# A change to a kernel

A Trainium2 kernel in raw Bass. Each change is traced through the code before it is run; then its result is given, and at the end why.

## The inputs

From the reference program:

~~~python
D_MODEL = 1024
BATCH = 1
SEQ = 256
DEPTH = 2
RET_HEADS = 4
RET_DK = 128
RET_DV = 128
GDN_HEADS = 4
GDN_DK = 128
GDN_DV = 128
CONV_K = 4
CHUNK = 64
ROPE_BASE = 10000.0
N_BRANCH = 2
BRANCH_W = 512
D_FF = 2816
N_EXPERTS = 8
TOP_K = 2
MOE_BLOCK = 256
EPS = 1e-6
N_DENSE = (DEPTH + 1) // 2
N_MOE = DEPTH // 2
RET_QK_W = RET_HEADS * RET_DK
RET_V_W = RET_HEADS * RET_DV
GDN_QK_W = GDN_HEADS * GDN_DK
GDN_V_W = GDN_HEADS * GDN_DV
CONV_CH = 2 * GDN_QK_W + GDN_V_W
IN_SPLITS = (RET_QK_W, RET_QK_W, RET_V_W, RET_V_W, CONV_CH, GDN_V_W, GDN_HEADS, GDN_HEADS, D_MODEL, D_MODEL)
IN_COLS = sum(IN_SPLITS)
kernel_name = 'hybrid_retention_gdn_moe_block'
_drawn_inputs = setup_inputs
def setup_inputs(seed: int = 0) -> dict:
    key = jax.random.key(seed)
    ks = jax.random.split(key, 20)
    f32 = jnp.float32
    def nrm(k, shape, fan_in):
        return jax.random.normal(k, shape, f32) * (fan_in ** -0.5)
    def gain(k, shape):
        return 1.0 + 0.02 * jax.random.normal(k, shape, f32)
    x = jax.random.normal(ks[0], (BATCH, SEQ, D_MODEL), f32)
    norm_mix = gain(ks[1], (DEPTH, D_MODEL))
    w_in = nrm(ks[2], (DEPTH, D_MODEL, IN_COLS), D_MODEL)
    conv_w = nrm(ks[3], (DEPTH, CONV_K, CONV_CH), CONV_K)
    a_log = jnp.log(jax.random.uniform(ks[4], (DEPTH, GDN_HEADS), f32, minval=1.0, maxval=16.0))
    dt = jnp.exp(jax.random.uniform(ks[5], (DEPTH, GDN_HEADS), f32, minval=math.log(1e-3), maxval=math.log(1e-1)))
    dt_bias = dt + jnp.log(-jnp.expm1(-dt))
    gdn_norm = gain(ks[6], (DEPTH, GDN_DV))
    w_branch = nrm(ks[7], (DEPTH, N_BRANCH, BRANCH_W, D_MODEL), BRANCH_W)
    w_out = nrm(ks[8], (DEPTH, D_MODEL, D_MODEL), D_MODEL)
    norm_ffn = gain(ks[9], (DEPTH, D_MODEL))
    dense_w_gate = nrm(ks[10], (N_DENSE, D_MODEL, D_FF), D_MODEL)
    dense_w_up = nrm(ks[11], (N_DENSE, D_MODEL, D_FF), D_MODEL)
    dense_w_down = nrm(ks[12], (N_DENSE, D_FF, D_MODEL), D_FF)
    router = nrm(ks[13], (N_MOE, D_MODEL, N_EXPERTS), D_MODEL)
    moe_w_gate = nrm(ks[14], (N_MOE, N_EXPERTS, D_MODEL, D_FF), D_MODEL)
    moe_w_up = nrm(ks[15], (N_MOE, N_EXPERTS, D_MODEL, D_FF), D_MODEL)
    moe_w_down = nrm(ks[16], (N_MOE, N_EXPERTS, D_FF, D_MODEL), D_FF)
    final_norm = gain(ks[17], (D_MODEL,))
    return {'x': x, 'norm_mix': norm_mix, 'w_in': w_in, 'conv_w': conv_w, 'a_log': a_log, 'dt_bias': dt_bias,
            'gdn_norm': gdn_norm, 'w_branch': w_branch, 'w_out': w_out, 'norm_ffn': norm_ffn,
            'dense_w_gate': dense_w_gate, 'dense_w_up': dense_w_up, 'dense_w_down': dense_w_down,
            'router': router, 'moe_w_gate': moe_w_gate, 'moe_w_up': moe_w_up, 'moe_w_down': moe_w_down,
            'final_norm': final_norm}
def setup_inputs(seed=0):
    import zlib
    import numpy as np
    out = dict(_drawn_inputs(seed))
    spreads = {}
    factors = {}
    for name, (base, spread) in spreads.items():
        noise = np.random.default_rng([zlib.crc32(name.encode()), seed]).standard_normal(out[name].shape)
        drawn = base * np.exp(spread * noise) if base else spread * noise
        out[name] = __import__('jax').numpy.asarray(drawn.astype(out[name].dtype))
    for name, factor in factors.items():
        out[name] = (out[name] * factor).astype(out[name].dtype)
    return out
~~~

## The kernel

This version passes the check below. Parts that the changes do not touch are left out, as marked.

~~~python
import math
from contextlib import ExitStack
import numpy as np
import concourse.bass as bass
from concourse import mybir
DM = 1024
SEQ = 256
DEPTH = 2
H = 4
DH = 128
CONV_K = 4
DFF = 2816
NEXP = 8
EPS = 1e-6
IN_COLS = 6152
P = 128
NT = SEQ // P
KD = DM // P
TH = NT * H
COL_RQ, COL_RK, COL_RV, COL_RG, COL_CONV, COL_GZ, COL_AB, COL_GATE = 0, 512, 1024, 1536, 2048, 3584, 4096, 4104
UNIT = 2048
SLOTS = 11
FF_CHUNK = 256
NCHUNK = DFF // FF_CHUNK
PASS_UNITS = 3 * NCHUNK
assert PASS_UNITS % SLOTS == 0
CONV_GROUPS = 3
FILL_GROUPS = [COL_RQ, COL_RK, COL_RV, COL_RG, COL_GZ]
GATE_GROUPS = 4
MIX_UNITS = 2 * (CONV_GROUPS + len(FILL_GROUPS) + GATE_GROUPS) + 4 + 4
LAYER0_UNITS = MIX_UNITS + PASS_UNITS
STATIC_UNITS = LAYER0_UNITS + MIX_UNITS
LEVELS = [1, 2, 4, 8, 16, 32, 64]
C_ID, C_ONE, C_TRI, C_MASK = 0, 128, 256, 384
C_ROT = C_MASK + 128 * len(LEVELS)
C_DEC = C_ROT + NT * 256
C_LOW = C_DEC + H * 256
# ... lines 38 to 44 stand in the diff
    i = np.arange(P)[None, :]
    c[:, C_ID:C_ID + P] = (i == j)
    c[:, C_ONE:C_ONE + P] = 1.0
    c[:, C_TRI:C_TRI + P] = (j <= i)
# ... lines 49 to 67 left out
    c[:, C_LOW:C_LOW + NEXP * NEXP] = (e[None, :] < e[:, None]).reshape(1, -1)
    c[:, C_IOTA:C_IOTA + P] = i
    return c
def build(nc, x, norm_mix, w_in, conv_w, a_log, dt_bias, gdn_norm, w_branch, w_out, norm_ffn,
# ... lines 72 to 77 stand in the diff
    ctx = ExitStack()
    with ctx:
        def sb(name, *shape):
            return ctx.enter_context(nc.sbuf_tensor(name, [P, *shape], f32))
        def sem(name):
            return ctx.enter_context(nc.semaphore(name))
# ... lines 84 to 89 stand in the diff
        par = sb("par", P)
        wab = sb("wab", DEPTH, KD, 8)
        wrt = sb("wrt", KD, NEXP)
# ... lines 93 to 98 stand in the diff
        work = sb("work", 4, TH * P)
        attnT = sb("attnT", TH, P)
        prod = qkvT[:, 8:12, :].rearrange("p a b -> p (a b)").rearrange("p (a b) -> p a b", b=P)
        umask = sb("umask", TH, P)
        rT = sb("rT", 2, H, SEQ)
        rv = sb("rv", NT, H * DH)
        rgs = sb("rgs", NT, H * DH)
        gzs = sb("gzs", NT, H * DH)
        st0 = umask[:, :, :].rearrange("p a b -> p (a b)").rearrange("p (h n) -> p h n", h=H)
# ... lines 108 to 133 stand in the diff
        at = [0]
        def small(n):
            at[0] += n
# ... lines 137 to 140 left out
        gx, nx, e1, den, s1, s2, poly, sp = (small(TH) for _ in range(8))
# ... lines 142 to 147 left out
        rqsq = small(TH)
        logit, rank, sel = small(NT * NEXP), small(NT * NEXP), small(NT * NEXP)
        gw = small(NT * NEXP)
# ... lines 151 to 158 stand in the diff
        ps = [ctx.enter_context(nc.psum_tensor(f"ps{n}", [P, 512], f32)) for n in range(8)]
        def quad(ap, n=4):
            return ap.rearrange("p (a b) -> p a b", a=n)
        def over(ap, n):
            return ap.unsqueeze(2).to_broadcast([P, ap.shape[1], n])
# ... lines 164 to 179 left out
        S = {name: sem("s_" + name) for name in PER_LAYER}
        N_CONST = 11
        s_const = sem("s_const")
        s_fnorm = sem("s_fnorm")
        s_zero = sem("s_zero")
        s_par_ps = sem("s_par_ps")
        s_par = sem("s_par")
        s_ea = sem("s_ea")
        unit_used = sem("unit_used")
        loaded = [sem(f"loaded{n}") for n in range(SLOTS)]
        dve_chain = sem("dve_chain")
        pool_chain = sem("pool_chain")
        ffn_th = sem("ffn_th")
        ffn_a1 = sem("ffn_a1")
        ffn_act = sem("ffn_act")
        ffn_drained = sem("ffn_drained")
        gcur_ready = sem("gcur_ready")
        pcur_ready = sem("pcur_ready")
# ... lines 198 to 210 stand in the diff
        router_ps = sem("router_ps")
        router_e = sem("router_e")
        router_in = sem("router_in")
        s_fin_ss = sem("s_fin_ss")
        s_fin_rs = sem("s_fin_rs")
        s_final = sem("s_final")
        s_out = sem("s_out")
        def upto(layer, name, k):
            assert 0 <= k < PER_LAYER[name], (name, k)
            return layer * PER_LAYER[name] + k + 1
        def unit(i):
            return ring[:, i % SLOTS, :]
# ... lines 223 to 242 left out
        def pass_order():
            o = []
            for c in range(NCHUNK):
                o += [("gate", c), ("up", c)]
# ... lines 247 to 252 stand in the diff
                return wd(cols).rearrange("(j p) n -> p j n", p=P)
            return (wg if kind == "gate" else wu)(cols).rearrange("(k p) n -> p k n", p=P)
        block = ctx.enter_context(nc.Block())
        @block.sync
        def _(sp):
            for dst, src in [
# ... lines 259 to 266 left out
                    (alog[:, :], a_log.rearrange("(o l) n -> o (l n)", o=1).to_broadcast([P, DEPTH * H])),
                    (dtb[:, :], dt_bias.rearrange("(o l) n -> o (l n)", o=1).to_broadcast([P, DEPTH * H])),
                    (gnorm[:, :, :].rearrange("p l n -> p (l n)"),
# ... lines 270 to 277 stand in the diff
            for layer in range(DEPTH):
                for src in mixer_units(layer):
                    load(i, src)
# ... lines 281 to 287 left out
            def expert_round(rnd):
                with sp.Fori(0, NEXP) as e:
                    for j, (kind, c) in enumerate(pass_order()):
# ... lines 291 to 299 stand in the diff
                expert_round(1)
            for t in range(NT):
                sp.wait_ge(s_final, t + 1)
                sp.dma_start(out[0, t * P:(t + 1) * P, :], hs[:, t, :]).then_inc(s_out, 16)
            sp.wait_ge(s_out, 16 * NT)
        @block.tensor
        def _(pe):
            mm = nc.tensor.matmul
            used = [0]
            def arrived(i):
                pe.wait_ge(loaded[i % SLOTS], 16 * (i // SLOTS + 1))
            def w(layer, name, k):
                pe.wait_ge(S[name], upto(layer, name, k))
# ... lines 313 to 320 left out
            def proj_block(layer, i, t, bank):
# ... lines 322 to 324 left out
                for k in range(KD):
                    m = mm(ps[bank][:, :], hnT[:, k, t * P:(t + 1) * P], block_of(i + k // 4)[:, k % 4, :],
                           start=(k == 0), stop=(k == KD - 1))
                    if t == 1 and k in (3, 7):
                        m.then_inc(unit_used, 1)
                    elif k == KD - 1:
                        m.then_inc(S["proj_first"], 1)
            def mixer(layer, base):
# ... lines 333 to 528 left out
                for r in range(2):
# ... lines 530 to 532 left out
                    for n in range(2):
# ... lines 534 to 540 left out
                        last.then_inc(unit_used, 1)
# ... lines 542 to 549 left out
                for n in range(4):
# ... lines 551 to 553 left out
                    for k in (2 * n, 2 * n + 1):
                        for t in range(NT):
                            for f in range(2):
                                last = mm(ps[4 + 2 * t + f][:, :], hnT[:, k, t * P:(t + 1) * P],
                                          v[:, k % 2, f * 512:(f + 1) * 512], start=(k == 0), stop=(k == KD - 1))
# ... lines 559 to 586 stand in the diff
                    for t in range(NT):
                        last = mm(ps[6 + k // 4][:, (k % 4) * P:(k % 4 + 1) * P], hs[:, t, k * P:(k + 1) * P],
                                  gsel[:, t, :], start=(t == 0), stop=(t == NT - 1))
                    if k % 4 == 3:
                        last.then_inc(xg_ps, 1)
                for t in range(NT):
                    last = nc.tensor.transpose(ps[1][:, t * P:(t + 1) * P], gsel[:, t, :], ident)
                last.then_inc(gt_ps, 1)
# ... lines 595 to 639 stand in the diff
                        last = mm(ps[4 - 2 * t + f][:, :], gselT[:, t, :], y_sb[:, f * 512:(f + 1) * 512],
# ... lines 641 to 653 stand in the diff
            norm_transposes(0, 1)
            w(0, "hnT_ready", 7)
            dense_pass(MIX_UNITS)
# ... lines 657 to 669 left out
            mm(ps[0][:, 2 * NEXP:3 * NEXP], ones, selm[:, NEXP:2 * NEXP], start=False, stop=True).then_inc(pos_ps, 1)
# ... lines 671 to 675 left out
        def _(act):
            go = nc.scalar.activation
            def w(layer, name, k):
                act.wait_ge(S[name], upto(layer, name, k))
            def scale_rows(layer, n):
                for t in range(NT):
                    w(layer, "rstd", n)
                    go(hs[:, t, :], h[:, t, :], ACT.Copy, scale=rs[:, t:t + 1]).then_inc(S["hs_ready"], 1)
            def mixer(layer, base):
# ... lines 685 to 687 left out
                go(tb, ps[6][:, 0:16].rearrange("p (t n) -> p t n", t=NT)[:, :, 4:8], ACT.Tanh,
                   scale=0.5).then_inc(S["gat_e"], 1)
                for g in range(CONV_GROUPS):
                    act.wait_ge(unit_used, base + 2 * g + 2)
                    for ct in range(4):
                        col = 32 + layer * 48 + 3 * 12 + 4 * g + ct
                        go(qkvT[:, 4 * g + ct, :], ps[2 * g + ct // 2][:, (ct % 2) * SEQ:(ct % 2 + 1) * SEQ],
                           ACT.Copy, scale=par[:, col:col + 1]).then_inc(S["tap0"], 1)
# ... lines 696 to 698 left out
                    go(th[:, :, :].rearrange("p a b -> p (a b)"),
                       qkvT[:, 4 * g:4 * g + 4, :].rearrange("p a b -> p (a b)"), ACT.Tanh,
                       scale=0.5).then_inc(S["th_conv"], 1)
# ... lines 702 to 711 left out
                def filler():
# ... lines 713 to 719 left out
                    else:
                        act.wait_ge(unit_used, base + 2 * CONV_GROUPS + 2 * g + 2)
                    if g == 2:
                        go(rv[:, t, :], ps[t][:, :], ACT.Copy).then_inc(S["rv_done"], 1)
                    else:
                        n = 2 * (g - 3) + t
                        w(layer, "rope_done" if g == 3 else "rg_done", 3 if g == 3 else t)
                        go(th[:, t, :], ps[t][:, :], ACT.Tanh, scale=0.5).then_inc(S["th_g"], 1)
                for lv in range(1, len(LEVELS)):
                    for t in range(NT):
# ... lines 730 to 733 left out
                        go(prod[:, 4 * t:4 * t + 4, :].rearrange("p a b -> p (a b)"), ps[2 + t][:, :],
                           ACT.Copy).then_inc(S["p_ready"], 1)
# ... lines 736 to 738 left out
                go(vnew[:, 0, :], ps[2][:, :], ACT.Copy).then_inc(S["vn_ready"], 1)
                w(layer, "rqT_ps", 0)
                go(rT[:, 0, 0:2, :], quad(ps[0][:, :], 2), ACT.Copy)
                go(rT[:, 0, 2:4, :], quad(ps[1][:, :], 2), ACT.Copy).then_inc(S["rqT_ready"], 1)
                w(layer, "st_ps", 0)
                go(state[:, :, :], quad(ps[3][:, :]), ACT.Copy).then_inc(S["st_ready"], 1)
                w(layer, "rkT_ps", 0)
                go(rT[:, 1, 0:2, :], quad(ps[4][:, :], 2), ACT.Copy)
                go(rT[:, 1, 2:4, :], quad(ps[5][:, :], 2), ACT.Copy).then_inc(S["rkT_ready"], 1)
                w(layer, "vn_ps", 1)
                go(vnew[:, 1, :], ps[4][:, :], ACT.Copy).then_inc(S["vn_ready"], 1)
                w(layer, "go_ps", 1)
                for g in range(GATE_GROUPS):
                    for t in range(NT):
                        if t == 0:
                            w(layer, "proj_first", 5 + g)
                        else:
                            act.wait_ge(unit_used, base + 2 * (CONV_GROUPS + len(FILL_GROUPS) + g) + 2)
                        go(gates[:, t, g * 512:(g + 1) * 512], ps[2 + t][:, :], ACT.Tanh,
                           scale=0.5).then_inc(S["gate_done"], 1)
                for r in range(2):
                    w(layer, "rt_ps", r)
                    go(rT[:, r, 0:2, :], quad(ps[4 + 2 * r][:, :], 2), ACT.Copy)
                    go(rT[:, r, 2:4, :], quad(ps[5 + 2 * r][:, :], 2), ACT.Copy).then_inc(S["rt_ready"], 1)
# ... lines 763 to 805 stand in the diff
            mixer(0, 0)
            scale_rows(0, 1)
# ... lines 808 to 816 stand in the diff
            with act.If(act.value_load(over_i[0:1, 0:1], min_val=0, max_val=1)):
                expert_round(1)
        @block.gpsimd
        def _(pool):
# ... lines 821 to 826 left out
            def w(layer, name, k):
                pool.wait_ge(S[name], upto(layer, name, k))
# ... lines 829 to 832 left out
            def mixer(layer, base):
                rstd(layer, 0)
                w(layer, "g_ready", 0)
                tt(einv, tiled(tri, TH), over(gcol, P), ALU.mult).then_inc(S["trig_ready"], 1)
# ... lines 837 to 844 left out
                tt(umask[:, :, :], tiled(ident, TH), over(cneg, P), ALU.mult).then_inc(S["diagc_ready"], 1)
# ... lines 846 to 871 left out
        def _(dve):
            V = nc.vector
            tt, tsc, stt = V.tensor_tensor, V.tensor_scalar, V.scalar_tensor_tensor
# ... lines 875 to 881 left out
            def w(layer, name, k):
                dve.wait_ge(S[name], upto(layer, name, k))
# ... lines 884 to 888 left out
            def norm(layer, n):
                sumsq(S["sumsq"])
                for m in range(4):
                    w(layer, "hT_ps", 4 * n + m)
                    col = 16 * n + layer * KD + 2 * m
                    sig(tt(hnT[:, 2 * m:2 * m + 2, :], quad(ps[m][:, :], 2), over(par[:, col:col + 2], SEQ),
                           ALU.mult), "hnT_ready")
            def mixer(layer, base):
# ... lines 897 to 923 left out
                for g in range(CONV_GROUPS):
                    for s in range(1, CONV_K):
                        for ct in range(4):
# ... lines 927 to 929 left out
                            col = 32 + layer * 48 + (3 - s) * 12 + n
# ... lines 931 to 995 left out
                def filler():
# ... lines 997 to 1001 left out
                    if g < 2:
# ... lines 1003 to 1009 left out
                        dst = rrot[:, g, t, :]
# ... lines 1011 to 1016 left out
                    else:
                        n = 2 * (g - 3) + t
                        w(layer, "th_g", n)
                        dst, name = (rgs, "rg_done") if g == 3 else (gzs, "gz_half")
# ... lines 1021 to 1076 left out
                dve.wait_ge(unit_used, base + MIX_UNITS - 6)
# ... lines 1078 to 1083 left out
                dve.wait_ge(unit_used, base + MIX_UNITS - 4)
# ... lines 1085 to 1091 left out
                    sig(tt(hs[:, t, :], gates[:, t, 0:DM], gates[:, t, DM:2 * DM], ALU.add), "m_ready")
                dve.wait_ge(unit_used, base + MIX_UNITS)
                for t in range(NT):
                    for f in range(2):
# ... lines 1096 to 1151 stand in the diff
                    for f in range(2):
                        c = slice(f * 512, (f + 1) * 512)
                        last = stt(h[:, t, c], ps[4 - 2 * t + f][:, :], gcur[:, t:t + 1], h[:, t, c],
                                   ALU.mult, ALU.add)
# ... lines 1156 to 1168 stand in the diff
            mixer(0, 0)
            norm(0, 1)
            dense_pass(MIX_UNITS)
# ... lines 1172 to 1186 left out
            tt(p0, tv[:, :, 1], tv[:, :, 0], ALU.subtract).then_inc(router_in, 1)
# ... lines 1188 to 1190 left out
            link(tt(p1, pd, p0, ALU.mult))
            link(tsc(sel, rank, 0.0, None, ALU.is_equal))
            link(tt(quad(gw, NT), quad(sel, NT), over(p0, NEXP), ALU.mult))
# ... lines 1194 to 1199 stand in the diff
            dve.wait_ge(pos_ps, 1)
            pv = quad(posm, NT)[:, :, 0:NEXP]
            link(tt(pv, quad(ps[0][:, 0:NT * NEXP], NT), quad(selm, NT), ALU.mult))
            tsc(posm, posm, -1.0, None, ALU.add).then_inc(moe_drained, 1)
# ... lines 1204 to 1206 left out
            V.tensor_copy(over_i[:, :], over_f).then_inc(over_ready, 1)
# ... lines 1208 to 1214 left out
            for t in range(NT):
                stt(hs[:, t, :], h[:, t, :], rs[:, t:t + 1], fnorm, ALU.mult, ALU.mult).then_inc(s_final, 1)
# ... lines 1217 to 1231 left out
~~~

## The check

Each version is built for the chip and then run in the instruction-level simulator with its race detector on. The run must end, and the outputs must be finite and agree with the reference within bounds. A version can fail by a data race, a semaphore race, a deadlock, NaN or inf, wrong values, a read of memory that it has not written, or a refusal by the build. The simulator fills memory that was never written with NaN and refuses most reads of bytes that still belong to an earlier tile.

## Change 1, to the kernel above

~~~diff
--- before.py
+++ after.py
@@ -38,7 +38,8 @@
 C_IOTA = C_LOW + NEXP * NEXP
 C_COLS = C_IOTA + P
 ROUNDS = 2
-NGATHER = NEXP + 1
+SPLITS = 3
+assert PASS_UNITS % SPLITS == 0
 def shape_constants():
     c = np.zeros((P, C_COLS), np.float32)
     j = np.arange(P)[:, None]
@@ -72,6 +73,7 @@
           dense_w_gate, dense_w_up, dense_w_down, router, moe_w_gate, moe_w_up, moe_w_down,
           final_norm, consts, out):
     f32 = mybir.dt.float32
+    f32r = mybir.dt.float32r
     ALU = mybir.AluOpType
     ACT = mybir.ActivationFunctionType
     AX = mybir.AxisListType
@@ -84,6 +86,7 @@
         ring = sb("ring", SLOTS, UNIT)
         h = sb("h", NT, DM)
         hs = sb("hs", NT, DM)
+        hnT_at = [nc.sbuf_base]
         hnT = sb("hnT", KD, SEQ)
         cst = sb("cst", C_COLS)
         rows = sb("rows", P)
@@ -93,6 +96,9 @@
         alog = sb("alog", DEPTH * H)
         dtb = sb("dtb", DEPTH * H)
         gnorm = sb("gnorm", DEPTH, DH)
+        sm = sb("sm", 640)
+        over_i = ctx.enter_context(nc.sbuf_tensor("over_i", [P, 1], mybir.dt.int32))
+        phase_base = (nc.sbuf_base + 31) // 32 * 32
         qkvT = sb("qkvT", 12, SEQ)
         th = sb("th", 2, 512)
         sq = sb("sq", 2, H, SEQ)
@@ -108,26 +114,44 @@
         st1 = sb("st1", H, P)
         bv = sb("bv", NT, H * DH)
         kdec = sb("kdec", H, DH)
-        sm = sb("sm", 640)
         decay, un, dinv, einv = (work[:, n, :].rearrange("p (a b) -> p a b", b=P) for n in range(4))
         vnew = work[:, 2, :].rearrange("p (t n) -> p t n", t=NT)
-        fnorm = work[:, 0, :]
         gates = work[:, :, :].rearrange("p a n -> p (a n)").rearrange("p (t n) -> p t n", t=NT)
         rrot = hs[:, :, :].rearrange("p a (b n) -> p a b n", b=NT)
         o_ret = sq[:, 0, :, :].rearrange("p a b -> p (a b)").rearrange("p (t n) -> p t n", t=NT)
         o_gdn = sq[:, 1, :, :].rearrange("p a b -> p (a b)").rearrange("p (t n) -> p t n", t=NT)
         state = sb("state", H, DH)
-        over_i = ctx.enter_context(nc.sbuf_tensor("over_i", [P, 1], mybir.dt.int32))
         rhs1 = prod[:, 0:4, :].rearrange("p a b -> p (a b)")
         qs_sb = prod[:, 4:8, :].rearrange("p a b -> p (a b)")
-        a1 = rT[:, :, :, :].rearrange("p a b c -> p (a b c)").rearrange("p (a n) -> p a n", n=512)
-        act_sb = a1[:, 2:4, :].rearrange("p a (j n) -> p a j n", j=2)
-        xgT = attnT
-        gsel = bv[:, 0, 0:NT * P].rearrange("p (t n) -> p t n", t=NT)
-        gselT = bv[:, 1, 0:NT * P].rearrange("p (t n) -> p t n", t=NT)
-        a_tok = rgs[:, 0, :].rearrange("p (b n) -> p b n", b=2)
-        actT = gzs[:, :, 0:2 * P].rearrange("p b (j n) -> p b j n", j=2)
-        y_sb = rv[:, :, :].rearrange("p a n -> p (a n)")
+        place = [phase_base]
+        def phase(name, dt, *shape, at=None):
+            if at is None:
+                at = place[0]
+                place[0] += 4 * int(np.prod(shape))
+            return nc.alloc_sbuf_tensor_at(name, [P, *shape], dt, offset=at)
+        w_hi = phase("w_hi", f32r, SPLITS, UNIT)
+        w_lo = phase("w_lo", f32r, SPLITS, UNIT)
+        th_f = phase("th_f", f32, 2, 2 * FF_CHUNK)
+        a1 = phase("a1", f32, 2, 2 * FF_CHUNK)
+        both = place[0]
+        x_hi = phase("x_hi", f32r, KD, SEQ)
+        x_lo = phase("x_lo", f32r, KD, SEQ)
+        dense_end = place[0]
+        place[0] = both
+        xg_hi = phase("xg_hi", f32r, KD, P)
+        xg_lo = phase("xg_lo", f32r, KD, P)
+        y_sb = phase("y_sb", f32, DM)
+        gsel = phase("gsel", f32, NT, P)
+        gselT = phase("gselT", f32, NT, P)
+        a_tok = phase("a_tok", f32, 2, FF_CHUNK)
+        assert max(dense_end, place[0]) <= nc.sbuf_usable_end
+        hn_at = hnT_at[0]
+        act_hi = phase("act_hi", f32r, 2, 2, SEQ, at=hn_at)
+        act_lo = phase("act_lo", f32r, 2, 2, SEQ, at=hn_at + 4 * 4 * SEQ)
+        actT_hi = phase("actT_hi", f32r, 2, 2, P, at=hn_at)
+        actT_lo = phase("actT_lo", f32r, 2, 2, P, at=hn_at + 4 * 4 * P)
+        fnorm_t = phase("fnorm_t", f32, DM, at=hn_at + 4 * 8 * P)
+        fnorm = fnorm_t[:, :]
         ident = cst[:, C_ID:C_ID + P]
         ones = cst[:, C_ONE:C_ONE + P]
         tri = cst[:, C_TRI:C_TRI + P]
@@ -151,8 +175,8 @@
         top = small(NT * 8)
         pd, p0, p1 = small(NT), small(NT), small(NT)
         gcur = small(NT)
-        posm = sm[:, at[0]:at[0] + NT * NGATHER]
-        at[0] += NT * NGATHER
+        posm = sm[:, at[0]:at[0] + NT * NEXP]
+        at[0] += NT * NEXP
         selm, pcur, cntm, over_f = small(NT * NEXP), small(NT), small(1), small(1)
         cmp1 = prod[:, 0, :].rearrange("p (t n) -> p t n", t=NT)
         cmp2 = prod[:, 1, :].rearrange("p (t n) -> p t n", t=NT)
@@ -198,13 +222,23 @@
         sel_ready = sem("sel_ready")
         pos_ps = sem("pos_ps")
         over_ready = sem("over_ready")
+        hi_ready = sem("hi_ready")
+        lo_ready = sem("lo_ready")
+        x_hi_ready = sem("x_hi_ready")
+        x_lo_ready = sem("x_lo_ready")
+        act_hi_ready = sem("act_hi_ready")
+        act_lo_ready = sem("act_lo_ready")
+        s_gain = sem("s_gain")
+        gained = sem("gained")
         g_built = sem("g_built")
         xg_ps = sem("xg_ps")
         gt_ps = sem("gt_ps")
-        xg_ready = sem("xg_ready")
+        xg_hi_ready = sem("xg_hi_ready")
+        xg_lo_ready = sem("xg_lo_ready")
         gt_ready = sem("gt_ready")
         aT_ps = sem("aT_ps")
-        aT_ready = sem("aT_ready")
+        aT_hi_ready = sem("aT_hi_ready")
+        aT_lo_ready = sem("aT_lo_ready")
         y_ready = sem("y_ready")
         sc_ps = sem("sc_ps")
         moe_drained = sem("moe_drained")
@@ -247,6 +281,8 @@
                 if c:
                     o.append(("down", c - 1))
             return o + [("down", NCHUNK - 1)]
+        def split_of(j):
+            return w_hi[:, j % SPLITS, :], w_lo[:, j % SPLITS, :]
         def pass_unit(wg, wu, wd, kind, c):
             cols = slice(c * FF_CHUNK, (c + 1) * FF_CHUNK)
             if kind == "down":
@@ -270,8 +306,11 @@
                      gdn_norm.rearrange("(o l) n -> o (l n)", o=1).to_broadcast([P, DEPTH * DH]))]:
                 sp.dma_start(dst, src).then_inc(s_const, 16)
             def load(i, src):
-                if i >= SLOTS:
-                    sp.wait_ge(unit_used, i - SLOTS + 1)
+                before = i - SLOTS
+                if MIX_UNITS <= before < LAYER0_UNITS:
+                    sp.wait_ge(lo_ready, before - MIX_UNITS + 1)
+                elif before >= 0:
+                    sp.wait_ge(unit_used, before + 1)
                 shape = unit(i).rearrange("p (k n) -> p k n", k=src.shape[1])
                 sp.dma_start(shape, src).then_inc(loaded[i % SLOTS], 16)
             i = 0
@@ -291,9 +330,10 @@
                         i = STATIC_UNITS + rnd * NEXP * PASS_UNITS + j
                         src = pass_unit(lambda s: moe_w_gate[0, e, :, s], lambda s: moe_w_up[0, e, :, s],
                                         lambda s: moe_w_down[0, e, s, :], kind, c)
-                        sp.wait_ge(unit_used, e * PASS_UNITS + (i - SLOTS + 1))
+                        sp.wait_ge(lo_ready, e * PASS_UNITS + ((1 + rnd * NEXP) * PASS_UNITS + j - SLOTS + 1))
                         shape = unit(i).rearrange("p (k n) -> p k n", k=src.shape[1])
                         sp.dma_start(shape, src).then_inc(loaded[i % SLOTS], 16)
+            sp.wait_ge(unit_used, STATIC_UNITS)
             expert_round(0)
             sp.wait_ge(over_ready, 1)
             with sp.If(sp.value_load(over_i[0:1, 0:1], min_val=0, max_val=1)):
@@ -559,28 +599,36 @@
                     last.then_inc(unit_used, 1)
                     i += 1
                 assert i == base + MIX_UNITS
+            def product(dst, xh, xl, yh, yl, start, stop):
+                mm(dst, xh, yh, start=start, stop=False)
+                mm(dst, xh, yl, start=False, stop=False)
+                return mm(dst, xl, yh, start=False, stop=stop)
             def dense_pass(base):
+                pe.wait_ge(x_lo_ready, 4)
                 for j, (kind, c) in enumerate(pass_order()):
-                    i = base + j
-                    arrived(i)
+                    pe.wait_ge(lo_ready, j + 1)
+                    wh, wl = split_of(j)
                     if kind == "down":
-                        pe.wait_ge(ffn_act, c + 1)
-                        v = unit(i).rearrange("p (j n) -> p j n", j=2)
+                        pe.wait_ge(act_lo_ready, c + 1)
+                        vh, vl = (v.rearrange("p (j n) -> p j n", j=2) for v in (wh, wl))
                         for jj in range(2):
                             for t in range(NT):
+                                tok = slice(t * P, (t + 1) * P)
                                 for f in range(2):
-                                    last = mm(ps[4 + 2 * t + f][:, :], act_sb[:, c % 2, jj, t * P:(t + 1) * P],
-                                              v[:, jj, f * 512:(f + 1) * 512],
-                                              start=(c == 0 and jj == 0), stop=(c == NCHUNK - 1 and jj == 1))
+                                    col = slice(f * 512, (f + 1) * 512)
+                                    last = product(ps[4 + 2 * t + f][:, :], act_hi[:, c % 2, jj, tok],
+                                                   act_lo[:, c % 2, jj, tok], vh[:, jj, col], vl[:, jj, col],
+                                                   c == 0 and jj == 0, c == NCHUNK - 1 and jj == 1)
                     else:
                         n = 2 * (c % 2) + (kind == "up")
                         if c >= 2:
                             pe.wait_ge(ffn_act, c - 1)
-                        v = unit(i).rearrange("p (k n) -> p k n", k=KD)
+                        vh, vl = (v.rearrange("p (k n) -> p k n", k=KD) for v in (wh, wl))
                         for jj in range(2):
+                            ff = slice(jj * P, (jj + 1) * P)
                             for k in range(KD):
-                                last = mm(ps[n][:, jj * SEQ:(jj + 1) * SEQ], v[:, k, jj * P:(jj + 1) * P],
-                                          hnT[:, k, :], start=(k == 0), stop=(k == KD - 1))
+                                last = product(ps[n][:, jj * SEQ:(jj + 1) * SEQ], vh[:, k, ff], vl[:, k, ff],
+                                               x_hi[:, k, :], x_lo[:, k, :], k == 0, k == KD - 1)
                     last.then_inc(unit_used, 1)
             def gather():
                 for k in range(KD):
@@ -595,45 +643,47 @@
             def transpose_act(q, c):
                 pe.wait_ge(ffn_act, q * NCHUNK + NCHUNK + c + 1)
                 if c >= 2:
-                    pe.wait_ge(aT_ready, q * NCHUNK + c - 1)
+                    pe.wait_ge(aT_lo_ready, q * NCHUNK + c - 1)
                 for jj in range(2):
                     last = nc.tensor.transpose(ps[6 + c % 2][:, jj * P:(jj + 1) * P],
                                                a_tok[:, c % 2, jj * P:(jj + 1) * P], ident)
                 last.then_inc(aT_ps, 1)
-            def expert_pass(rnd, e):
+            def expert_pass(rnd, e, final):
                 q = e + rnd * NEXP
-                g = e + rnd * NGATHER
-                pe.wait_ge(xg_ready, 2 * g + 2)
-                pe.wait_ge(gt_ready, g + 1)
+                pe.wait_ge(xg_lo_ready, 2 * q + 2)
+                pe.wait_ge(gt_ready, q + 1)
                 for j, (kind, c) in enumerate(pass_order()):
-                    i = STATIC_UNITS + rnd * NEXP * PASS_UNITS + j
                     if kind == "down" and c == NCHUNK - 1:
                         transpose_act(q, c)
-                    pe.wait_ge(loaded[i % SLOTS], e * (16 * PASS_UNITS // SLOTS) + 16 * (i // SLOTS + 1))
+                    pe.wait_ge(lo_ready, q * PASS_UNITS + PASS_UNITS + j + 1)
+                    wh, wl = split_of(j)
                     if kind == "down":
-                        pe.wait_ge(aT_ready, q * NCHUNK + c + 1)
+                        pe.wait_ge(aT_lo_ready, q * NCHUNK + c + 1)
                         if c == 0:
                             pe.wait_ge(moe_drained, q * 2 + 1)
-                        v = unit(i).rearrange("p (j n) -> p j n", j=2)
+                        vh, vl = (v.rearrange("p (j n) -> p j n", j=2) for v in (wh, wl))
                         for jj in range(2):
                             for f in range(2):
-                                last = mm(ps[4 + f][:, :], actT[:, c % 2, jj, :], v[:, jj, f * 512:(f + 1) * 512],
-                                          start=(c == 0 and jj == 0), stop=(c == NCHUNK - 1 and jj == 1))
+                                col = slice(f * 512, (f + 1) * 512)
+                                last = product(ps[4 + f][:, :], actT_hi[:, c % 2, jj, :], actT_lo[:, c % 2, jj, :],
+                                               vh[:, jj, col], vl[:, jj, col],
+                                               c == 0 and jj == 0, c == NCHUNK - 1 and jj == 1)
                     else:
                         n = 2 * (c % 2) + (kind == "up")
                         if kind == "gate":
                             pe.wait_ge(ffn_act, q * NCHUNK + NCHUNK + c - 1)
                             if c == 1:
                                 pe.wait_ge(moe_drained, q * 2 + 1)
-                        v = unit(i).rearrange("p (k n) -> p k n", k=KD)
+                        vh, vl = (v.rearrange("p (k n) -> p k n", k=KD) for v in (wh, wl))
                         for k in range(KD):
-                            last = mm(ps[n][:, 0:FF_CHUNK], xgT[:, k, :], v[:, k, :],
-                                      start=(k == 0), stop=(k == KD - 1))
+                            last = product(ps[n][:, 0:FF_CHUNK], xg_hi[:, k, :], xg_lo[:, k, :],
+                                           vh[:, k, :], vl[:, k, :], k == 0, k == KD - 1)
                     last.then_inc(unit_used, 1)
                     if kind == "gate" and c:
                         transpose_act(q, c - 1)
-                pe.wait_ge(g_built, g + 2)
-                gather()
+                if not final:
+                    pe.wait_ge(g_built, q + 2)
+                    gather()
                 pe.wait_ge(y_ready, q + 1)
                 for t in range(NT):
                     for f in range(2):
@@ -641,13 +691,12 @@
                                   start=True, stop=True)
                     last.then_inc(sc_ps, 1)
             def expert_round(rnd):
-                pe.wait_ge(g_built, rnd * NGATHER + 1)
-                if rnd:
-                    pe.wait_ge(xg_ready, 2 * NGATHER)
-                    pe.wait_ge(gt_ready, NGATHER)
+                pe.wait_ge(gained, 2)
+                pe.wait_ge(g_built, rnd * NEXP + 1)
                 gather()
-                with pe.Fori(0, NEXP) as e:
-                    expert_pass(rnd, e)
+                with pe.Fori(0, NEXP - 1) as e:
+                    expert_pass(rnd, e, False)
+                expert_pass(rnd, NEXP - 1, True)
             pe.wait_ge(s_const, 16 * N_CONST)
             nc.tensor.transpose(ps[7][:, 0:P], rows[:, :], ident).then_inc(s_par_ps, 1)
             mixer(0, 0)
@@ -763,43 +812,85 @@
                 for m in range(4):
                     w(layer, "mT_ps", m)
                     go(hnT[:, 2 * m:2 * m + 2, :], quad(ps[m][:, :], 2), ACT.Copy).then_inc(S["mT_ready"], 1)
+            def split_high(it, off, j, load_value):
+                act.wait_ge(loaded[(MIX_UNITS + j) % SLOTS], load_value)
+                act.wait_ge(unit_used, off + (j - SPLITS + 1))
+                go(split_of(j)[0], unit(MIX_UNITS + j), ACT.Copy).then_inc(hi_ready, 1)
+            def dense_load_value(j):
+                return 16 * ((MIX_UNITS + j) // SLOTS + 1)
+            def expert_load_value(q, j):
+                return q * (16 * PASS_UNITS // SLOTS) + 16 * ((STATIC_UNITS + j) // SLOTS + 1)
             def dense_pass(base):
-                order = pass_order()
-                for c in range(NCHUNK):
-                    act.wait_ge(unit_used, base + order.index(("gate", c)) + 1)
-                    if c >= 2:
-                        act.wait_ge(ffn_a1, c - 1)
-                    go(th[:, c % 2, :], ps[2 * (c % 2)][:, :], ACT.Tanh, scale=0.5).then_inc(ffn_th, 1)
+                for m in range(4):
+                    w(0, "hnT_ready", 4 + m)
+                    go(x_hi[:, 2 * m:2 * m + 2, :], hnT[:, 2 * m:2 * m + 2, :], ACT.Copy).then_inc(x_hi_ready, 1)
+                for j in range(SPLITS):
+                    split_high(0, base, j, dense_load_value(j))
+                for j, (kind, c) in enumerate(pass_order()):
+                    if kind == "gate":
+                        act.wait_ge(unit_used, base + j + 1)
+                        if c >= 2:
+                            act.wait_ge(ffn_a1, c - 1)
+                        go(th_f[:, c % 2, :], ps[2 * (c % 2)][:, :], ACT.Tanh, scale=0.5).then_inc(ffn_th, 1)
+                    elif kind == "up":
+                        act.wait_ge(ffn_act, c + 1)
+                        if c == 0:
+                            act.wait_ge(x_lo_ready, 4)
+                        if c >= 2:
+                            act.wait_ge(unit_used, base + pass_order().index(("down", c - 2)) + 1)
+                        go(act_hi[:, c % 2, :, :].rearrange("p j n -> p (j n)"), a1[:, c % 2, :],
+                           ACT.Copy).then_inc(act_hi_ready, 1)
+                    if j + SPLITS < PASS_UNITS:
+                        split_high(0, base, j + SPLITS, dense_load_value(j + SPLITS))
             def copy_actT(q, c):
                 act.wait_ge(aT_ps, q * NCHUNK + c + 1)
                 if c >= 2:
                     act.wait_ge(unit_used, q * PASS_UNITS + STATIC_UNITS + pass_order().index(("down", c - 2)) + 1)
-                go(actT[:, c % 2, :, :], quad(ps[6 + c % 2][:, 0:2 * P], 2), ACT.Copy).then_inc(aT_ready, 1)
+                go(actT_hi[:, c % 2, :, :], quad(ps[6 + c % 2][:, 0:2 * P], 2), ACT.Copy).then_inc(aT_hi_ready, 1)
+            def copy_gathered(g):
+                for m in range(2):
+                    act.wait_ge(xg_ps, g * 2 + m + 1)
+                    go(xg_hi[:, 4 * m:4 * m + 4, :], quad(ps[6 + m][:, :]), ACT.Copy).then_inc(xg_hi_ready, 1)
             def copy_gselT(g):
                 act.wait_ge(gt_ps, g + 1)
-                go(gselT, quad(ps[1][:, 0:NT * P], NT), ACT.Copy).then_inc(gt_ready, 1)
-            def expert_pass(rnd, e):
+                go(gselT[:, :, :], quad(ps[1][:, 0:NT * P], NT), ACT.Copy).then_inc(gt_ready, 1)
+            def expert_pass(rnd, e, final):
                 q = e + rnd * NEXP
                 off = q * PASS_UNITS + STATIC_UNITS
-                order = pass_order()
-                for c in range(NCHUNK):
-                    act.wait_ge(unit_used, off + order.index(("gate", c)) + 1)
-                    act.wait_ge(ffn_a1, q * NCHUNK + NCHUNK + c - 1)
-                    go(th[:, c % 2, 0:FF_CHUNK], ps[2 * (c % 2)][:, 0:FF_CHUNK], ACT.Tanh,
-                       scale=0.5).then_inc(ffn_th, 1)
-                    if c:
-                        copy_actT(q, c - 1)
-                copy_actT(q, NCHUNK - 1)
-                act.wait_ge(unit_used, off + PASS_UNITS)
-                for f in range(2):
-                    last = go(y_sb[:, f * 512:(f + 1) * 512], ps[4 + f][:, :], ACT.Copy)
-                last.then_inc(y_ready, 1)
+                for j, (kind, c) in enumerate(pass_order()):
+                    if kind == "gate":
+                        act.wait_ge(unit_used, off + j + 1)
+                        act.wait_ge(ffn_a1, q * NCHUNK + NCHUNK + c - 1)
+                        go(th_f[:, c % 2, 0:FF_CHUNK], ps[2 * (c % 2)][:, 0:FF_CHUNK], ACT.Tanh,
+                           scale=0.5).then_inc(ffn_th, 1)
+                        if c:
+                            copy_actT(q, c - 1)
+                    elif (kind, c) == ("down", NCHUNK - 2):
+                        copy_actT(q, NCHUNK - 1)
+                    elif (kind, c) == ("down", NCHUNK - 1):
+                        act.wait_ge(unit_used, off + PASS_UNITS)
+                        for f in range(2):
+                            last = go(y_sb[:, f * 512:(f + 1) * 512], ps[4 + f][:, :], ACT.Copy)
+                        last.then_inc(y_ready, 1)
+                        if not final:
+                            copy_gathered(q + 1)
+                    if j + SPLITS < PASS_UNITS:
+                        split_high(q + 1, off, j + SPLITS, expert_load_value(q, j + SPLITS))
+                    elif not final:
+                        jn = j + SPLITS - PASS_UNITS
+                        split_high(q + 2, off + PASS_UNITS, jn, expert_load_value(q + 1, jn))
                 act.wait_ge(sc_ps, q * 2 + 2)
-                copy_gselT(e + (rnd * NGATHER + 1))
+                if not final:
+                    copy_gselT(q + 1)
             def expert_round(rnd):
-                copy_gselT(rnd * NGATHER)
-                with act.Fori(0, NEXP) as e:
-                    expert_pass(rnd, e)
+                q = rnd * NEXP
+                copy_gathered(q)
+                for j in range(SPLITS):
+                    split_high(q + 1, q * PASS_UNITS + STATIC_UNITS, j, expert_load_value(q, j))
+                copy_gselT(q)
+                with act.Fori(0, NEXP - 1) as e:
+                    expert_pass(rnd, e, False)
+                expert_pass(rnd, NEXP - 1, True)
             act.wait_ge(s_const, 16 * N_CONST)
             go(ea, alog[:, :], ACT.Exp).then_inc(s_ea, 1)
             act.wait_ge(s_par, 1)
@@ -808,9 +899,9 @@
             dense_pass(MIX_UNITS)
             mixer(1, LAYER0_UNITS)
             scale_rows(1, 1)
-            act.wait_ge(S["m_ready"], upto(1, "m_ready", 1))
+            act.dma_start(y_sb[:, :], norm_ffn[1:2, :].to_broadcast([P, DM])).then_inc(s_gain, 16)
+            act.wait_ge(router_in, 1)
             act.dma_start(fnorm, final_norm.rearrange("(o n) -> o n", o=1).to_broadcast([P, DM])).then_inc(s_fnorm, 16)
-            act.wait_ge(router_in, 1)
             go(pd, p0, ACT.Exp).then_inc(router_e, 1)
             expert_round(0)
             act.wait_ge(over_ready, 1)
@@ -1096,56 +1187,89 @@
                         c = slice(f * 512, (f + 1) * 512)
                         sig(stt(h[:, t, c], ps[4 + 2 * t + f][:, :], 0.5, h[:, t, c], ALU.mult, ALU.add), "h_upd")
                 w(layer, "h_upd", 3)
+            def split_low(it, off, j):
+                dve.wait_ge(hi_ready, it * PASS_UNITS + (j + 1))
+                dve.wait_ge(unit_used, off + (j - SPLITS + 1))
+                wh, wl = split_of(j)
+                tt(wl, unit(MIX_UNITS + j), wh.bitcast(f32), ALU.subtract).then_inc(lo_ready, 1)
             def dense_pass(base):
-                order = pass_order()
-                for c in range(NCHUNK):
+                for m in range(4):
+                    dve.wait_ge(x_hi_ready, m + 1)
+                    w(0, "hnT_ready", 4 + m)
+                    tt(x_lo[:, 2 * m:2 * m + 2, :], hnT[:, 2 * m:2 * m + 2, :],
+                       x_hi[:, 2 * m:2 * m + 2, :].bitcast(f32), ALU.subtract).then_inc(x_lo_ready, 1)
+                for j in range(SPLITS):
+                    split_low(0, base, j)
+                for j, (kind, c) in enumerate(pass_order()):
                     b = c % 2
-                    dve.wait_ge(ffn_th, c + 1)
-                    stt(a1[:, b, :], th[:, b, :], 1.0, ps[2 * b][:, :], ALU.add, ALU.mult).then_inc(ffn_a1, 1)
-                    dve.wait_ge(ffn_a1, c + 1)
-                    dve.wait_ge(unit_used, base + order.index(("up", c)) + 1)
-                    if c >= 2:
-                        dve.wait_ge(unit_used, base + order.index(("down", c - 2)) + 1)
-                    stt(act_sb[:, b, :, :].rearrange("p j n -> p (j n)"), a1[:, b, :], 0.5, ps[2 * b + 1][:, :],
-                        ALU.mult, ALU.mult).then_inc(ffn_act, 1)
+                    if kind == "gate":
+                        dve.wait_ge(ffn_th, c + 1)
+                        if c >= 2:
+                            dve.wait_ge(act_lo_ready, c - 1)
+                        stt(a1[:, b, :], th_f[:, b, :], 1.0, ps[2 * b][:, :], ALU.add, ALU.mult).then_inc(ffn_a1, 1)
+                    elif kind == "up":
+                        dve.wait_ge(ffn_a1, c + 1)
+                        dve.wait_ge(unit_used, base + j + 1)
+                        stt(a1[:, b, :], a1[:, b, :], 0.5, ps[2 * b + 1][:, :],
+                            ALU.mult, ALU.mult).then_inc(ffn_act, 1)
+                        dve.wait_ge(act_hi_ready, c + 1)
+                        dve.wait_ge(ffn_act, c + 1)
+                        tt(act_lo[:, b, :, :].rearrange("p j n -> p (j n)"), a1[:, b, :],
+                           act_hi[:, b, :, :].rearrange("p j n -> p (j n)").bitcast(f32),
+                           ALU.subtract).then_inc(act_lo_ready, 1)
+                    if j + SPLITS < PASS_UNITS:
+                        split_low(0, base, j + SPLITS)
                 dve.wait_ge(unit_used, base + PASS_UNITS)
                 for t in range(NT):
                     for f in range(2):
                         c = slice(f * 512, (f + 1) * 512)
                         tt(h[:, t, c], h[:, t, c], ps[4 + 2 * t + f][:, :], ALU.add).then_inc(ffn_drained, 1)
                 dve.wait_ge(ffn_drained, 4)
-            def build_gsel(g, e):
+            def build_gsel(q, e):
                 V.tensor_copy(pcur.unsqueeze(2), quad(posm, NT)[:, :, bass.ds(e, 1)]).then_inc(pcur_ready, 1)
-                dve.wait_ge(pcur_ready, g + 1)
+                dve.wait_ge(pcur_ready, q + 1)
                 for t in range(NT):
                     last = tsc(gsel[:, t, :], cst[:, C_IOTA:C_IOTA + P], pcur[:, t:t + 1], None, ALU.is_equal)
                 last.then_inc(g_built, 1)
-            def copy_gathered(g):
+            def low_gathered(q):
                 for m in range(2):
-                    dve.wait_ge(xg_ps, g * 2 + m + 1)
-                    col = 16 + KD + 4 * m
-                    tt(xgT[:, 4 * m:4 * m + 4, :], quad(ps[6 + m][:, :]), over(par[:, col:col + 4], P),
-                       ALU.mult).then_inc(xg_ready, 1)
-            def expert_pass(rnd, e):
+                    dve.wait_ge(xg_hi_ready, q * 2 + m + 1)
+                    tt(xg_lo[:, 4 * m:4 * m + 4, :], quad(ps[6 + m][:, :]),
+                       xg_hi[:, 4 * m:4 * m + 4, :].bitcast(f32), ALU.subtract).then_inc(xg_lo_ready, 1)
+            def low_actT(q, c):
+                dve.wait_ge(aT_hi_ready, q * NCHUNK + c + 1)
+                tt(actT_lo[:, c % 2, :, :], quad(ps[6 + c % 2][:, 0:2 * P], 2),
+                   actT_hi[:, c % 2, :, :].bitcast(f32), ALU.subtract).then_inc(aT_lo_ready, 1)
+            def expert_pass(rnd, e, final):
                 q = e + rnd * NEXP
-                g = e + (rnd * NGATHER + 1)
                 off = q * PASS_UNITS + STATIC_UNITS
-                order = pass_order()
                 V.tensor_copy(gcur.unsqueeze(2), quad(gw, NT)[:, :, bass.ds(e, 1)]).then_inc(gcur_ready, 1)
-                for c in range(NCHUNK):
+                for j, (kind, c) in enumerate(pass_order()):
                     b = c % 2
-                    dve.wait_ge(ffn_th, q * NCHUNK + NCHUNK + c + 1)
-                    stt(a1[:, b, 0:FF_CHUNK], th[:, b, 0:FF_CHUNK], 1.0, ps[2 * b][:, 0:FF_CHUNK],
-                        ALU.add, ALU.mult).then_inc(ffn_a1, 1)
-                    dve.wait_ge(ffn_a1, q * NCHUNK + NCHUNK + c + 1)
-                    dve.wait_ge(unit_used, off + order.index(("up", c)) + 1)
-                    if c >= 2:
-                        dve.wait_ge(aT_ps, q * NCHUNK + c - 1)
-                    stt(a_tok[:, b, :], a1[:, b, 0:FF_CHUNK], 0.5, ps[2 * b + 1][:, 0:FF_CHUNK],
-                        ALU.mult, ALU.mult).then_inc(ffn_act, 1)
-                dve.wait_ge(gt_ps, g)
-                build_gsel(g, e + 1)
-                copy_gathered(g)
+                    if kind == "gate":
+                        dve.wait_ge(ffn_th, q * NCHUNK + NCHUNK + c + 1)
+                        stt(a1[:, b, 0:FF_CHUNK], th_f[:, b, 0:FF_CHUNK], 1.0, ps[2 * b][:, 0:FF_CHUNK],
+                            ALU.add, ALU.mult).then_inc(ffn_a1, 1)
+                        if c:
+                            low_actT(q, c - 1)
+                    elif kind == "up":
+                        dve.wait_ge(ffn_a1, q * NCHUNK + NCHUNK + c + 1)
+                        dve.wait_ge(unit_used, off + j + 1)
+                        if c >= 2:
+                            dve.wait_ge(aT_ps, q * NCHUNK + c - 1)
+                        stt(a_tok[:, b, :], a1[:, b, 0:FF_CHUNK], 0.5, ps[2 * b + 1][:, 0:FF_CHUNK],
+                            ALU.mult, ALU.mult).then_inc(ffn_act, 1)
+                        if c == NCHUNK - 1 and not final:
+                            dve.wait_ge(gt_ps, q + 1)
+                            build_gsel(q + 1, e + 1)
+                    elif c == NCHUNK - 2:
+                        low_actT(q, NCHUNK - 1)
+                    elif c == NCHUNK - 1 and not final:
+                        low_gathered(q + 1)
+                    if j + SPLITS < PASS_UNITS:
+                        split_low(q + 1, off, j + SPLITS)
+                    elif not final:
+                        split_low(q + 2, off + PASS_UNITS, j + SPLITS - PASS_UNITS)
                 dve.wait_ge(gcur_ready, q + 1)
                 for t in range(NT):
                     dve.wait_ge(sc_ps, q * 2 + t + 1)
@@ -1156,13 +1280,17 @@
                     last.then_inc(moe_drained, 1)
                 dve.wait_ge(moe_drained, q * 2 + 3)
             def expert_round(rnd):
+                q = rnd * NEXP
                 if rnd:
                     link(tsc(posm, posm, -float(P), None, ALU.add))
-                    dve.wait_ge(gt_ps, NGATHER)
-                build_gsel(rnd * NGATHER, 0)
-                copy_gathered(rnd * NGATHER)
-                with dve.Fori(0, NEXP) as e:
-                    expert_pass(rnd, e)
+                    dve.wait_ge(gt_ps, NEXP)
+                build_gsel(q, 0)
+                low_gathered(q)
+                for j in range(SPLITS):
+                    split_low(q + 1, q * PASS_UNITS + STATIC_UNITS, j)
+                with dve.Fori(0, NEXP - 1) as e:
+                    expert_pass(rnd, e, False)
+                expert_pass(rnd, NEXP - 1, True)
             dve.wait_ge(s_par_ps, 1)
             V.tensor_copy(par[:, :], ps[7][:, 0:P]).then_inc(s_par, 1)
             dve.wait_ge(s_par, 1)
@@ -1194,6 +1322,9 @@
             link(tsc(sel, rank, 1.0, None, ALU.is_equal))
             link(tt(quad(sel, NT), quad(sel, NT), over(p1, NEXP), ALU.mult))
             link(tt(gw, gw, sel, ALU.add))
+            dve.wait_ge(s_gain, 16)
+            for t in range(NT):
+                tt(hs[:, t, :], hs[:, t, :], y_sb[:, :], ALU.mult).then_inc(gained, 1)
             tsc(selm, rank, 1.0, None, ALU.is_le).then_inc(sel_ready, 1)
             dve.wait_ge(sel_ready, 1)
             link(V.memset(posm, 0.0))
~~~

### Trace

1. Inventory, in diff order.
- `SPLITS = 3` is added and `NGATHER` goes.
- A `sm`/`over_i` move is followed by `phase_base`. Phase tensors `w_hi`, `w_lo`, `th_f`, `a1`, `x_hi`, `x_lo` and the expert set overlay the mixer buffers. `act_*`, `actT_*` and `fnorm_t` overlay `hnT`.
- `posm` shrinks to NT*NEXP. New semaphores include `hi_ready`, `lo_ready`, `x_*`, `xg_*`, `aT_*`, `gained`.
- SP: ring reuse is gated by `lo_ready`, and a wait for `unit_used` at STATIC_UNITS is added.
- PE: `product` issues three matmuls on split operands. The last expert is peeled, and the `loaded` waits leave PE's FFN passes.
- ACT: `split_high`, the gathered copies, DMAs into `y_sb` and `fnorm`.
- DVE: `split_low`, the residuals, and the gain multiply on `hs`.

2. Space of the overlay, from `phase_base`. `w_hi` is 3*2048*4 = 24576 bytes, equal to `qkvT` 12288 + `th` 4096 + `sq` 8192. `w_lo` is another 24576, over `work` 16384, `attnT` 4096 and `umask` 4096. `th_f` and `a1` take the 8192 of `rT`. `x_hi` and `x_lo` take 16384 over `rv`, `rgs`, `gzs`, `st1` and part of `bv`. The dense total is 73728 bytes, which does not extend beyond the mixer buffers by this sum.

3. Does ACT overwrite `sq` or `qkvT` while layer 0 still needs them? The first `go(x_hi...)` follows `w(0, "hnT_ready", 4 + m)`, and those increments follow the second norm of the layer, after the output projection. `gates` lies under `w_lo` and is read by DVE before `m_ready`, well before `split_low`. That chain covers the entry to the dense pass.

4. Dense pass, unit numbers. CONV_GROUPS 3, five fill groups and four gate groups give MIX_UNITS = 2*12 + 8 = 32. PASS_UNITS = 33, LAYER0_UNITS = 65, STATIC_UNITS = 97. `split_high` waits on `loaded[(MIX_UNITS + j) % SLOTS]` with 16*((32+j)//11 + 1). For j = 0: slot 10, value 48; units 10, 21, 32 fill slot 10, so the third load is unit 32. For j = 1: slot 0, value 64, units 0, 11, 22, 33. For j = 32: slot 64 % 11 = 9, value 96, and unit 64 is the sixth load of slot 9. All agree.

5. Dense reuse of the split slots. For j = 3 ACT waits for `unit_used` at 32 + 1, which PE gives after unit j = 0, and `w_hi` slot 0 is then free. DVE waits on the same count. PE waits for `lo_ready` j + 1, which follows `hi_ready`. Ring unit 43 (before = 32) waits for `lo_ready` 1, after both readers. Each reuse is gated on its true readers.

6. `act_hi` for c = 0 overlays `hnT`. ACT first waits for `x_lo_ready` 4, by when ACT and DVE have read all of `hnT`. For c = 2 it waits for the down unit of c = 0. `a1` at c = 2 waits for `act_lo_ready` 1. In place `a1` is DVE-only apart from ACT's read, which is covered by `act_hi_ready` before `act_lo`.

7. Expert pass, loads. SP uses i = 97 + rnd*264 + j, `unit(i)`, `loaded[i % SLOTS]`. Since 97 % 11 = 9 and 264 % 11 = 0, j = 0 goes to slot 9, j = 1 (unit 98) to slot 10, j = 2 (unit 99) to slot 0, j = 3 (unit 100) to slot 1.

8. Does the expert split read those slots? `split_high` and `split_low` name `unit(MIX_UNITS + j)` in every call, the expert calls included. 32 % 11 = 10, so j = 0 reads slot 10, j = 1 reads slot 0 and j = 2 reads slot 1. PASS_UNITS is a multiple of 11, but the distance from 32 to 97 is 65 = 33 + 32, and 65 % 11 = 10. The bases therefore differ by one slot: expert reads are one slot ahead of the loads.

9. The semaphore values in the first expert. `expert_load_value(0, 0)` = 16*(97//11 + 1) = 144, applied to `loaded[10]`. Static loads of slot 10 are units 10 to 87, eight of them, 128; unit 98 makes 144. So j = 0 waits for unit 98 and reads it, which is up chunk 0 in place of gate chunk 0.

10. j = 1: value 16*(98//11 + 1) = 144 on `loaded[0]`. Static units 0, 11, ..., 88 are nine loads, already 144. The wait passes without unit 99. ACT then runs `go(split_of(1)[0], unit(33), ...)` over slot 0.

11. Is the DMA of unit 99 into slot 0 ordered against that read? Its wait on SP is `lo_ready` at 33 + 2 - 10 = 25, met since the dense pass, plus `unit_used` 97, met when the mixer ends. SP issues unit 99 just after unit 98. ACT has waited only for unit 98's completion (step 9). The Trainium skill's DMA page states that two DMAs on one queue are not ordered in completion, and only the full semaphore count shows landing. No wait takes `loaded[0]` to 160 before the read, and no increment from the read gates unit 99. ACT's read, and DVE's `split_low` read behind `hi_ready`, are both unordered with the DMA write.

12. j = 2: slot 1, value 160; static loads give nine, 144, and unit 100 gives 160, so it waits for j = 3's unit. The pattern is a shift by one, with a missing wait whenever the read falls on slot 0 (j = 1, 12, 23).

13. End of the round. For q = 7, j = 32 reads slot 9 with value 7*48 + 16*(129//11 + 1) = 528. Slot 9 receives eight static loads and 24 expert loads, 512. Unless round 1 loads more, ACT would wait for ever there. That lies seven experts later.

14. Other places. `y_sb` gets `norm_ffn` by DMA and DVE waits for `s_gain` 16; PE's `gather` waits for `gained` 2. `fnorm` lands in the upper half of `hnT` after `router_in`. The router lines that read `hnT` are left out, so nothing is claimed of them. `xg_lo` subtracts one PSUM input from an SBUF one, which VectorE may do.

15. Weighing. The riskiest part is the ring base of the split in the expert pass. The shift brings wrong weights, and later a starved wait, but the earliest certain fault is the unordered read of ring slot 0 at expert 0, j = 1, against the DMA of unit 99. A race detector should report that before any output is compared. The forecast is a data race.

Verdict before the run: it fails with a data race (chance of passing: 3 in 100).

### Result

The version failed with a data race.

~~~text
RaceCondition: Single-core race (core 0)
READ(ring) without proper synchronization with prior op WRITE(ring) that updates loaded0 to 160, but this READ only waited on loaded0 >= 144. The prior op is SDMA packets on HWDGE queue of SP (qSPDynamicHW) engines 0,1,2,3,4,5,6,7,8,9,10,11,12,13,14,15 (#110 on engine 0).
Prior Instruction I-290 :  SP DMACopy out=[dt.float32@ring_set:[[22528, 128], [256, 8], [1, 256]], R64[SP_bcreg0_lo:SP_bcreg0_hi]] in=[dt.float32@in_moe_w_gate_dram_set:R[SP_tmp_288][[2816, 128], [360448, 8], [1, 256]], R64[SP_bcreg0_lo:SP_bcreg0_hi]] queue=qSPDynamicHW mode=Copy oob_is_err=True cce_op=AluOpType.bypass single_packet=False ant_dge_precooked=True  update:S[loaded0]+=16
Current Instruction I-7555 : ACT Activation wait:S[unit_used]>=96 out=[dt.float32r@w_hi_49_set+2048:[[6144, 128], [1, 2048]]] in=[dt.float32@ring_set:[[22528, 128], [1, 2048]], 0, 1, 0] func=ActivationFunctionType.Copy  update:S[hi_ready]++1
~~~

## Why change 1 failed

Another version passed the same check. Against the failing version (the hunks that bear on the fault; 4 others are left out):

~~~diff
--- before.py
+++ after.py
@@ -812,10 +812,10 @@
                 for m in range(4):
                     w(layer, "mT_ps", m)
                     go(hnT[:, 2 * m:2 * m + 2, :], quad(ps[m][:, :], 2), ACT.Copy).then_inc(S["mT_ready"], 1)
-            def split_high(it, off, j, load_value):
-                act.wait_ge(loaded[(MIX_UNITS + j) % SLOTS], load_value)
+            def split_high(first, off, j, load_value):
+                act.wait_ge(loaded[(first + j) % SLOTS], load_value)
                 act.wait_ge(unit_used, off + (j - SPLITS + 1))
-                go(split_of(j)[0], unit(MIX_UNITS + j), ACT.Copy).then_inc(hi_ready, 1)
+                go(split_of(j)[0], unit(first + j), ACT.Copy).then_inc(hi_ready, 1)
             def dense_load_value(j):
                 return 16 * ((MIX_UNITS + j) // SLOTS + 1)
             def expert_load_value(q, j):
@@ -875,10 +875,10 @@
                         if not final:
                             copy_gathered(q + 1)
                     if j + SPLITS < PASS_UNITS:
-                        split_high(q + 1, off, j + SPLITS, expert_load_value(q, j + SPLITS))
+                        split_high(STATIC_UNITS, off, j + SPLITS, expert_load_value(q, j + SPLITS))
                     elif not final:
                         jn = j + SPLITS - PASS_UNITS
-                        split_high(q + 2, off + PASS_UNITS, jn, expert_load_value(q + 1, jn))
+                        split_high(STATIC_UNITS, off + PASS_UNITS, jn, expert_load_value(q + 1, jn))
                 act.wait_ge(sc_ps, q * 2 + 2)
                 if not final:
                     copy_gselT(q + 1)
@@ -886,7 +886,7 @@
                 q = rnd * NEXP
                 copy_gathered(q)
                 for j in range(SPLITS):
-                    split_high(q + 1, q * PASS_UNITS + STATIC_UNITS, j, expert_load_value(q, j))
+                    split_high(STATIC_UNITS, q * PASS_UNITS + STATIC_UNITS, j, expert_load_value(q, j))
                 copy_gselT(q)
                 with act.Fori(0, NEXP - 1) as e:
                     expert_pass(rnd, e, False)
@@ -1187,11 +1187,11 @@
                         c = slice(f * 512, (f + 1) * 512)
                         sig(stt(h[:, t, c], ps[4 + 2 * t + f][:, :], 0.5, h[:, t, c], ALU.mult, ALU.add), "h_upd")
                 w(layer, "h_upd", 3)
-            def split_low(it, off, j):
+            def split_low(it, first, off, j):
                 dve.wait_ge(hi_ready, it * PASS_UNITS + (j + 1))
                 dve.wait_ge(unit_used, off + (j - SPLITS + 1))
                 wh, wl = split_of(j)
-                tt(wl, unit(MIX_UNITS + j), wh.bitcast(f32), ALU.subtract).then_inc(lo_ready, 1)
+                tt(wl, unit(first + j), wh.bitcast(f32), ALU.subtract).then_inc(lo_ready, 1)
             def dense_pass(base):
                 for m in range(4):
                     dve.wait_ge(x_hi_ready, m + 1)
@@ -1267,9 +1267,9 @@
                     elif c == NCHUNK - 1 and not final:
                         low_gathered(q + 1)
                     if j + SPLITS < PASS_UNITS:
-                        split_low(q + 1, off, j + SPLITS)
+                        split_low(q + 1, STATIC_UNITS, off, j + SPLITS)
                     elif not final:
-                        split_low(q + 2, off + PASS_UNITS, j + SPLITS - PASS_UNITS)
+                        split_low(q + 2, STATIC_UNITS, off + PASS_UNITS, j + SPLITS - PASS_UNITS)
                 dve.wait_ge(gcur_ready, q + 1)
                 for t in range(NT):
                     dve.wait_ge(sc_ps, q * 2 + t + 1)
@@ -1287,7 +1287,7 @@
                 build_gsel(q, 0)
                 low_gathered(q)
                 for j in range(SPLITS):
-                    split_low(q + 1, q * PASS_UNITS + STATIC_UNITS, j)
+                    split_low(q + 1, STATIC_UNITS, q * PASS_UNITS + STATIC_UNITS, j)
                 with dve.Fori(0, NEXP - 1) as e:
                     expert_pass(rnd, e, False)
                 expert_pass(rnd, NEXP - 1, True)
~~~

`split_high` reads `unit(MIX_UNITS + j)` and waits on `loaded[(MIX_UNITS + j) % SLOTS]` in expert calls too, while the value comes from `STATIC_UNITS + j` and SP loads at `STATIC_UNITS`. 32 % 11 = 10 but 97 % 11 = 9, so expert reads stand one slot ahead of the loads.

The named instruction is j = 1 of the first expert: its output is `w_hi`+2048 and its `unit_used` wait is 97 + (1 - 3 + 1) = 96. It reads slot 0 and waits for 16 * (98 // 11 + 1) = 144 on `loaded0`. Units 0, 11, ..., 88 are nine loads, already 144. SP's load of unit 99 into slot 0 raises the count to 160, and nothing orders it with the read. The message states this rule: a read that waited for 144 does not follow a write that gives 160.

The repair passes `STATIC_UNITS` as `first` in the expert calls of `split_high` and `split_low`. Then j = 1 reads slot 10, whose eight static loads give 128, so 144 needs unit 98. This cures the fault.

A chip would be harmed: by the code the experts use shifted weights, and the Trainium skill's DMA page says only the full count shows that data landed. In the kernel before the change PE used `i = STATIC_UNITS + rnd * NEXP * PASS_UNITS + j` for both slot and wait.

The trace in hindsight. The forecast was right. Steps 8 to 11 decided it, and the message gives their numbers: `loaded0`, 144 against 160, the write from SP's queue.

Step 14 is false in "subtracts one PSUM input from an SBUF one": `low_gathered` takes `quad(ps[6 + m][:, :])` first and `xg_hi` second under `ALU.subtract`, so SBUF is subtracted from PSUM. Its router remark rests on left-out lines.

The wait for ever in step 13 was not run. Its sums hold, 336 + 192 = 528 against 32 * 16 = 512. The passing version lacks it: j = 32 then waits on slot 8, where nine static and 24 expert loads give 528.

The overlay and dense-pass doubts of steps 2 to 6 are settled only for the simulator, by the repaired version's pass.

To carry over. When a new helper serves several passes over one ring, compute slot, semaphore and wait value for each caller modulo the ring length, and check that all three come from the same base as the load; here 32 and 97 differ by 65, which is 10 modulo 11.
